# A change to a kernel

A Trainium2 kernel in raw Bass. Each change is traced through the code before it is run; then its result is given, and at the end why.

## The inputs

From the reference program:

~~~python
D_MODEL = 1024
BATCH = 1
SEQ = 256
DEPTH = 2
N_MIXERS = 2
N_META = 16
GDN_HEADS = 8
GDN_HEAD_DIM = 128
GDN_WIDTH = GDN_HEADS * GDN_HEAD_DIM
GDN_CONV = 4
CHUNK = 64
META_PAD = (-N_META) % CHUNK
SC_WIDTH = D_MODEL
SC_CONV = 3
D_FF = 2816
FFN_CONV = 3
N_LAYERS_A = (DEPTH + 1) // 2
N_LAYERS_B = DEPTH // 2
ALPHA = (2.0 * DEPTH) ** 0.25
BETA_INIT = (8.0 * DEPTH) ** -0.25
LN_EPS = 1e-5
RMS_EPS = 1e-6
L2_EPS = 1e-6
Q_BLOCK = 128
P_DIM = 256
MLA_HEADS = 8
MLA_NOPE = 64
MLA_ROPE = 32
MLA_V = 64
Q_LORA = 256
KV_LORA = 256
ROPE_BASE = 10000.0
SB_HEADS = 8
SB_DIM = 64
FOX_HEADS = 16
FOX_DIM = 64
D_FF_2 = ((-(-8 * D_MODEL // 3)) + 255) // 256 * 256
DEEPNORM_ALPHA = (2.0 * DEPTH) ** 0.25
DEEPNORM_BETA = (8.0 * DEPTH) ** -0.25
N_EVEN = (DEPTH + 1) // 2
N_ODD = DEPTH // 2
IN_A = Q_LORA + KV_LORA + MLA_ROPE
IN_B = 3 * SB_HEADS * SB_DIM
IN_C = 3 * FOX_HEADS * FOX_DIM + FOX_HEADS
MIX_A = MLA_HEADS * MLA_V + SB_HEADS * SB_DIM
def setup_inputs(seed=0):
    out = dict(first_inputs(seed))
    for name, value in second_inputs(seed + 1).items():
        if name != "x":
            out[name + "_2"] = value
    return out
def setup_inputs(seed=0):
    import zlib
    import numpy as np
    out = dict(_drawn_inputs(seed))
    spreads = {}
    factors = {'a_norm': 8.0, 'a_q_norm_2': 8.0, 'a_kv_norm_2': 8.0, 'ple_b_gate_2': 8.0}
    for name, (base, spread) in spreads.items():
        noise = np.random.default_rng([zlib.crc32(name.encode()), seed]).standard_normal(out[name].shape)
        drawn = base * np.exp(spread * noise) if base else spread * noise
        out[name] = __import__('jax').numpy.asarray(drawn.astype(out[name].dtype))
    for name, factor in factors.items():
        out[name] = (out[name] * factor).astype(out[name].dtype)
    return out
~~~

## The kernel

This version passes the check below. Parts that the changes do not touch are left out, as marked.

~~~python
from contextlib import ExitStack
import numpy as np
import concourse.bass as bass
from concourse import mybir
F32 = mybir.dt.float32
F32R = mybir.dt.float32r
ALU = mybir.AluOpType
ACT = mybir.ActivationFunctionType
AX = mybir.AxisListType.X
P = 128
D = 1024
KT = D // P
SEQ, META = 256, 16
L = SEQ + META
# ... lines 15 to 19 left out
SUB = 16
# ... lines 21 to 43 left out
_CONST_B = [("mla_mask", 384), ("fox_mask", 384), ("sb_mask", P), ("neg_tri", P), ("neg_ones", P),
            ("rope", SEQ), ("sel", 16)]
def _columns(names):
    at, n = {}, 0
    for name, c in names:
        at[name] = n
# ... lines 50 to 70 left out
X_SETS = ["h0", "gdn", "ln0", "ln1", "b", "ln2", "ln3", "x3", "att", "ln4", "ln5", "ple", "fox", "ln6", "ln7"]
# ... lines 72 to 96 left out
Q_PART = [slice(0, META + CH), slice(META + CH, L)]
PART = [slice(0, N_MIX - CH), slice(N_MIX - CH, N_MIX)]
# ... lines 99 to 104 left out
def build(nc, w, h0, par, ca, cb, cs, pin, out):
    with ExitStack() as ctx:
        sems = {}
        def S(name):
            if name not in sems:
                sems[name] = ctx.enter_context(nc.semaphore(name))
            return sems[name]
        def sb(name, shape, dt=F32, where=ctx):
            return where.enter_context(nc.sbuf_tensor(name, shape, dt))
# ... lines 114 to 119 left out
        x_hi = sb("x_hi", [P, KT, L], F32R)
        x_lo = sb("x_lo", [P, KT, L], F32R)
# ... lines 122 to 136 left out
        def C(name, rows=slice(0, P), n=None):
            n = dict(_CONST_A)[name] if n is None else n
            if CA[name] < 2 * P:
                return con[rows, CA[name]:CA[name] + n]
            return con_g[rows, CA[name] - 2 * P:CA[name] - 2 * P + n]
# ... lines 142 to 174 left out
            v_new, v_new0, v_wide = T[:, 0:8, :], T[:, 16, :], T[:, 8:16, :]
            scratch = X[:, :, :].rearrange("p a n -> p (a n)")
            e_own, y_own = [scratch[:, i:i + 272].rearrange("p (a n) -> p a n", n=SUB) for i in (0, PROB * P - 272)]
            BETA, NEG_G, TO_END, E_G, SS, K_SCALE, K_DEC, K_NORM, NEG_E = range(9)
        cv = sb("cv", [P, 2, N_MIX])
        sl = sb("sl", [P, 2, N_MIX])
        av = sb("av", [P, 2, N_MIX])
        con_b = sb("con_b", [P, NCB])
        p_hi = sb("p_hi", [P, 2, 2, SEQ], F32R)
        p_lo = sb("p_lo", [P, 2, 2, SEQ], F32R)
        smx = sb("smx", [P, 4, 384])
# ... lines 186 to 192 stand in the diff
            a_hi = sb("a_hi", [P, FT, N_FFN0], F32R, where=ffn)
            a_lo = sb("a_lo", [P, FT, N_FFN0], F32R, where=ffn)
            tu = sb("tu", [P, 2, L], where=ffn)
            tg = sb("tg", [P, 2, L], where=ffn)
        with ExitStack() as mix:
            yb_hi = sb("yb_hi", [P, KT, N_B], F32R, where=mix)
            yb_lo = sb("yb_lo", [P, KT, N_B], F32R, where=mix)
        with ExitStack() as ple:
            pp = sb("pp", [P, KT, SEQ], where=ple)
        with ExitStack() as att:
            c_hi = sb("c_hi", [P, 4, SEQ], F32R, where=att)
# ... lines 204 to 210 left out
            v_s, v_m = [sq[:, :, :].rearrange("p a n -> p (a n)")[:, 1024 * i:1024 * i + 1024].rearrange("p (i n) -> p i n", i=2) for i in range(2)]
            with ExitStack() as early:
                y3_hi = sb("y3_hi", [P, KT, SEQ], F32R, where=early)
                y3_lo = sb("y3_lo", [P, KT, SEQ], F32R, where=early)
            rem_s = sb("rem_s", [P, 2, 384], where=att)
            att_s = sb("att_s", [P, 2, 384], where=att)
            q_t = sb("q_t", [P, 8, SEQ], where=att)
        with ExitStack() as fox:
            q_f = sb("q_f", [P, 16, SEQ], F32R, where=fox)
            k_f = sb("k_f", [P, 16, SEQ], F32R, where=fox)
            k_fl = sb("k_fl", [P, 16, SEQ], F32R, where=fox)
# ... lines 222 to 229 stand in the diff
        def CBv(name, rows=slice(0, P)):
            return con_b[rows, CB[name]:CB[name] + dict(_CONST_B)[name]]
        block = ctx.enter_context(nc.Block())
        def proj_out(gate, j):
            pair = (misc[2], misc[3]) if j == 0 else (acc[(gate + 2) % RING], acc[(gate + 3) % RING])
            return [pair[m // 2][:, (m % 2) * SEQ:(m % 2) * SEQ + SEQ] for m in range(4)]
        def v_banks(g):
            first = U["f_v"] + 2 * g
            return [acc[first % RING], acc[(first + 1) % RING]]
        def halves_of(pair):
            return [pair[m // 2][:, (m % 2) * SEQ:(m % 2) * SEQ + SEQ] for m in range(4)]
# ... lines 241 to 255 left out
        def block_of(n):
            return C("heads").unsqueeze(1).unsqueeze(3).to_broadcast([P, n, 8, SUB])
        def one_head(base, hd, sign=0):
            at, rows = (0, slice(0, 40)) if base == 0 else (8, slice(64, P))
            return pick[rows, 16 * sign + at + hd:16 * sign + at + hd + 1].to_broadcast([rows.stop - rows.start, P])
# ... lines 261 to 263 left out
        def _(sp):
            sp.dma_start(raw[:, 0, :], w[0]).then_inc(S("raw0"), 16)
            for half in range(2):
                sp.dma_start(h[:, 4 * half:4 * half + 4, :], h0[:, 4 * half:4 * half + 4, :]).then_inc(S(f"h0_in{half}"), 16)
# ... lines 268 to 294 left out
        def at(t, j, cols=slice(None)):
            return t[:, j, cols] if isinstance(j, int) else t[:, bass.ds(j, 1), cols].rearrange("p a n -> p (a n)")
        @block.tensor
        def _(pe):
# ... lines 299 to 306 left out
            def panels(u0, n, N, x_set=None, x=(x_hi, x_lo)):
# ... lines 308 to 320 left out
            def first_pair(u0, N, x_set, order, released, x=(x_hi, x_lo), between=None):
                hi, lo = X_HI_BEFORE[x_set], X_LO_BEFORE[x_set]
                for i, k in enumerate(order):
                    c = slice(k * P, k * P + P)
                    for q, u in enumerate((u0, u0 + 1)):
                        if i == 0:
                            pe.wait_ge(S("lo_ready"), u + 1)
                            pe.wait_ge(S("acc_used"), released + q if released < u0 else u0)
                            pe.wait_ge(S("x_hi"), hi + 1)
                        elif q == 0:
                            pe.wait_ge(S("x_hi"), hi + i + 1)
# ... lines 332 to 356 left out
            def spin(n, o):
                for _ in range(n):
                    pe.matmul(o[:, 0:512], spun[:, :], spun[:, :].unsqueeze(1).to_broadcast([P, 4, P]), start=True, stop=True)
# ... lines 360 to 369 left out
            def row_stage(n, N, operand):
# ... lines 371 to 375 left out
                def ready(u, k):
# ... lines 377 to 379 left out
                    else:
                        pe.wait_ge(S("x_ready"), k + (X_LO_BEFORE[("gdn", "b", "att", "fox")[n // 2]] + 1))
# ... lines 382 to 410 left out
            def mixed(k, N):
                return x_hi[:, M_ORDER[k], 0:N], x_lo[:, M_ORDER[k], 0:N]
            def hidden(k, N):
                return at(a_hi, k, slice(0, N)), at(a_lo, k, slice(0, N))
            def tile_of_x(k, N):
                return x_hi[:, k, 0:N], x_lo[:, k, 0:N]
# ... lines 417 to 427 left out
            for k in range(KT):
                pe.wait_ge(S("x_ready"), 4 * (k // 2) + 4) if k < 4 else pe.wait_ge(S("x_low"), k // 2 - 1)
                c = slice(k * P, k * P + P)
                mm = three(acc[U["ba"] % RING][:, 0:L], w_hi[:, U["ba"] % RING, c], w_lo[:, U["ba"] % RING, c], x_hi[:, k, 0:L], x_lo[:, k, 0:L], k == 0, k == KT - 1)
# ... lines 432 to 439 left out
            def decay(b):
                o = take(f"decay{b}")
                pe.matmul(o[:, 0:512], masks[:, 0, :], masks[:, 1, :].unsqueeze(1).to_broadcast([P, 4, P]), start=True, stop=False)
# ... lines 443 to 456 left out
            def square_sums(name, cols):
                o = take(name)
                for j in range(HEADS_A):
                    mm = pe.matmul(o[0:8, 0:cols.stop - cols.start], col_sum(j, 8), sq[:, j, cols], start=(j == 0), stop=(j == HEADS_A - 1))
# ... lines 461 to 582 left out
            for n in range(5):
                if n == 0:
                    pe.wait_ge(S("y_set"), 1)
                elif n == 1:
                    pe.wait_ge(S("y_mid_set"), 1)
                elif n == 3:
                    pe.wait_ge(S("y_set"), 2)
                turned(f"xb{n}", [Y[:, p, :] for p in range(4 * n, min(4 * n + 4, PROB))])
            for lv in LEVELS:
# ... lines 592 to 600 left out
                elif lv == 5:
# ... lines 602 to 678 left out
            def tokens(u0, tiles, xh, xl, banks):
                n = tiles // 2
                for j in range(n):
# ... lines 682 to 684 left out
                    for i in range(2):
                        for kk in range(2):
                            k = 2 * j + kk
                            wc = slice(kk * 512, kk * 512 + 512)
                            tk = slice(i * P, i * P + P)
                            o = banks[i][:, 0:512]
                            f, l = k == 0, k == tiles - 1
                            pe.matmul(o, xh[:, k, tk], w_hi[:, slot, wc], start=f, stop=False)
                            pe.matmul(o, xl[:, k, tk], w_hi[:, slot, wc], start=False, stop=False)
                            mm = pe.matmul(o, xh[:, k, tk], w_lo[:, slot, wc], start=False, stop=l)
# ... lines 695 to 725 left out
            pe.wait_ge(S("c_ready"), 2)
            four(U["m_ukn"], c_hi[:, 0:2, :], c_lo[:, 0:2, :], halves_of(misc[2:4]))
            pe.wait_ge(S("acc_used"), U["m_sbv"])
            pe.wait_ge(S("c_ready"), 4)
            four(U["m_uq"], c_hi[:, 2:4, :], c_lo[:, 2:4, :], halves_of(acc[0:2]))
            four(U["m_uq"] + 1, c_hi[:, 2:4, :], c_lo[:, 2:4, :], halves_of(acc[2:4]))
            def scores_mla(hd):
                pe.wait_ge(S("q_rope"), hd // 4 + 1)
                o = misc[2]
                kq = (k_m[0:96, hd, :], q_m[0:96, hd, :])
                pe.matmul(o[:, 0:128], kq[1][:, 0:P], kq[0][:, 0:P], start=True, stop=True)
# ... lines 737 to 748 stand in the diff
                    if base + hd >= 2:
                        pe.wait_ge(S("sm_max"), base + hd - 1)
                    scores(hd).then_inc(S("sm_scores"), 1)
                def turn(hd):
                    g = base + hd
                    pe.wait_ge(S("sm_probs"), g + 1)
                    if g >= 2:
                        pe.wait_ge(S("sm_turned_copied"), g - 1)
                    o = misc[2 + hd % 2]
                    for j in range(3):
                        mm = pe.transpose(o[:, j * P:j * P + P], prob[:, g % 2, j * P:j * P + P], C("ident"))
                    mm.then_inc(S("sm_turned"), 1)
                def times_v(hd):
                    g = base + hd
                    pe.wait_ge(S("sm_turned_copied"), g + 1)
                    rows = slice(64 * (hd % 2), 64 * (hd % 2) + 64)
# ... lines 765 to 770 left out
                    pe.matmul(ob[rows, 0:256], v(0, hd), pT[:, 0:256], start=True, stop=False)
                    pe.matmul(ob[rows, 128:256], v(1, hd), pT[:, 256:384], start=False, stop=True).then_inc(S("pv_done"), 1)
# ... lines 773 to 790 left out
            def two_halves(ob, hd, v, weights):
                rows = slice(64 * (hd % 2), 64 * (hd % 2) + 64)
                pe.matmul(ob[rows, 0:256], v[:, 0, hd * 64:hd * 64 + 64], weights[:, 0:256], start=True, stop=False)
                return pe.matmul(ob[rows, 128:256], v[:, 1, hd * 64:hd * 64 + 64], weights[:, 256:384], start=False, stop=True)
# ... lines 795 to 812 left out
            def sb_sums(hd):
                pe.wait_ge(S("sb_rem"), hd + 1)
                o, rem = misc[hd % 2], rem_s[:, hd % 2, :]
                pe.matmul(o[:, 0:256], CBv("neg_tri"), rem[:, 0:256], start=False, stop=False, skip_group_check=True)
                pe.matmul(o[:, 128:256], CBv("neg_ones"), rem[:, 256:384], start=False, stop=False, skip_group_check=True)
                pe.matmul(o[:, 256:384], CBv("neg_tri"), rem[:, 256:384], start=False, stop=True, skip_group_check=True).then_inc(S("sb_sum"), 1)
# ... lines 819 to 844 left out
            def ffn_and_ple(i, n, up, dn, proj, gate):
                ups(n - 1, up, SEQ)
                row_stage(n, SEQ, hidden)
                pe.wait_ge(S("p_split"), 1)
                pe.wait_ge(S("acc_used"), dn + 2)
                four(proj, p_hi[:, i], p_lo[:, i], proj_out(gate, 0))
                pe.wait_ge(S("acc_used"), dn + 4)
                four(proj + 1, p_hi[:, i], p_lo[:, i], proj_out(gate, 1))
                first_pair(gate, SEQ + 2, f"ln{n}", LAST_ORDER[n], dn + 5, between=(n, SEQ))
                pe.wait_ge(S("acc_used"), gate)
                panels(gate + 2, 6, SEQ + 2)
            ffn_and_ple(0, 5, U["up2"], U["down2"], U["proj0"], U["gate0"])
            pair_by_tile(U["f_f"], SEQ, "ple", (yp_hi, yp_lo))
            panels(U["f_qk"] + 1, 9, SEQ, None, (yp_hi, yp_lo))
            mean_of_h(6, SEQ)
# ... lines 860 to 867 stand in the diff
            tokens(U["f_v"] + 4, KT, yp_hi, yp_lo, v_banks(1))
            pe.wait_ge(S("hm_set"), 7)
            o_base[0] = 8
            softmax_heads(16, 8, scores_fox, lambda i, hd: v_f[:, i, hd // 8, (hd % 8) * 64:(hd % 8) * 64 + 64])
            row_stage(6, SEQ, tile_of_x)
            ffn_and_ple(1, 7, U["up3"], U["down3"], U["proj1"], U["gate1"])
        @block.scalar
        def _(act):
            A = nc.scalar.activation
            def loaded(u, s):
                slot = s % RING
                act.wait_ge(S(f"raw{slot}"), (u - slot) * 4 + 16 if not isinstance(u, int) else 16 * (u // RING + 1))
                return slot
            def row_mean(u, s):
                if s in ROW_BASE:
# ... lines 883 to 885 left out
                    A(unused[:, :], raw[:, slot, :], ACT.Identity, scale=-1.0 / D, accum_out=negmean[:, slot:slot + 1]).then_inc(S("w_mean"), 1)
# ... lines 887 to 900 left out
            def layer_norm(n, N):
                u0, nk = U[ROWS[n]], ROW_UNITS[n]
                full = (nk - 8) // RING
                for j in range(2):
                    act.wait_ge(S("unit_done"), u0 + j + 1)
                    if j == 0:
                        g0 = PC[f"ln_b{n}"]
                        A(x_hi[:, :, N:N + 1], prm[:, g0:g0 + 8].unsqueeze(2), ACT.Copy).then_inc(S("b_hi"), 1)
# ... lines 909 to 921 left out
                for j, m in enumerate(LAST_ORDER[n]):
# ... lines 923 to 926 left out
                    A(x_hi[:, m, 0:N], r[:, m, 0:N], ACT.Copy, scale=par_col(f"ln_g{n}", m)).then_inc(S("x_hi"), 1)
# ... lines 928 to 932 left out
            def deviation(n, N):
                act.wait_ge(S("ln_var"), n + 1)
                A(std[:, 0, 0:N], misc[0][:, 0:N], ACT.Sqrt, bias=eps[:, 0:1], scale=1.0 / D).then_inc(S("ln_std"), 1)
            def gain_and_bias(n, which, k, N):
                act.wait_ge(S("ln_h1"), KT * which + k + 1)
                A(h[:, k, 0:N], h[:, k, 0:N], ACT.Identity, bias=par_col(f"ln_b{n}", k), scale=par_col(f"ln_g{n}", k)).then_inc(S("ln_h"), 1)
            def mean_read(c, N):
                act.wait_ge(S("h_mean"), c)
                A(hm[:, 0:N], misc[3][:, 0:N], ACT.Copy, scale=1.0 / D).then_inc(S("hm_set"), 1)
# ... lines 942 to 946 left out
            for k in range(4):
                act.wait_ge(S(f"h0_in{k // 2}"), 16)
                A(x_hi[:, 2 * k:2 * k + 2, :], h[:, 2 * k:2 * k + 2, :], ACT.Copy).then_inc(S("x_hi"), 1)
# ... lines 950 to 963 left out
            A(gt[:, 1, :], gt[:, 0, :], ACT.Exp, scale=-1.0).then_inc(S("gate_act"), 1)
# ... lines 965 to 969 left out
            A(rows_a[top, :], gt[top, 1, :], ACT.Exp, scale=-1.0).then_inc(S("gate_act"), 1)
            ahead(U["ba"], U["ba"])
            def first_tap(j):
# ... lines 973 to 976 left out
                A(conv_a[:, j % 2, :], acc[u % RING][:, 0:L], ACT.Copy, scale=one_of(j * 4 + 3, "a_conv")).then_inc(S("tap0"), 1)
# ... lines 978 to 994 left out
            A(col[:, E_G, :], col[:, NEG_G, :], ACT.Exp, scale=-1.0)
# ... lines 996 to 1009 left out
            A(hm[:, 0:L], o[:, 0:L], ACT.Copy, scale=1.0 / D).then_inc(freed("mean"), 1)
# ... lines 1011 to 1031 left out
            def scaled(name, dst, kind, which):
                o = bank_of(act, name)
                for i, (j, p) in enumerate(which):
                    a = A(dst[:, j, :], o[:, P * i:P * i + P], ACT.Copy, scale=col[:, kind, p:p + 1])
# ... lines 1036 to 1081 left out
            A(x_hi[:, :, PART[0]], r[:, :, PART[0]], ACT.Copy).then_inc(S("x_hi_early"), 1)
            for i in range(2):
                act.wait_ge(S("o_gated"), i + 2)
                A(x_hi[:, 4 * i:4 * i + 4, PART[1]], r[:, 4 * i:4 * i + 4, PART[1]], ACT.Copy).then_inc(S("x_hi"), 4)
# ... lines 1086 to 1090 left out
            def up_phase(u0, N, conv):
                base = ups[0] * FT
                cbase = sum(up_conv[:ups[0]]) * FT
                def pair(u, s, j, last=False):
# ... lines 1095 to 1100 left out
                    if conv is not None:
                        M = N - 2
                        A(cv[:, par, 0:M], tu[:, par, 0:M], ACT.Copy, scale=par_col(conv, j * 3)).then_inc(S("ffn_tap0"), 1)
# ... lines 1104 to 1151 left out
            def yb_high(k):
                act.wait_ge(S("b_done"), k + 1)
                A(yb_hi[:, k, 0:N_B], r[:, k, 0:N_B], ACT.Copy).then_inc(S("x_hi"), 1)
# ... lines 1155 to 1165 left out
            A(mask_r[:, 0, :], CBv("sb_mask"), ACT.Copy)
# ... lines 1167 to 1171 left out
            def x3_high(k):
# ... lines 1173 to 1175 left out
                else:
                    act.wait_ge(S("ln_times"), k - 3)
                    a = A(y3_hi[:, k, :], r[:, k, 0:SEQ], ACT.Identity, scale=par_col("ln_g3", k), bias=par_col("ln_b3", k))
                a.then_inc(S("x_hi"), 1)
            for j in range(5):
# ... lines 1181 to 1185 left out
                elif j < 4:
# ... lines 1187 to 1192 left out
            def c_deviation(j):
                act.wait_ge(S("c_sum"), j + 1)
                A(std[:, j, 0:SEQ], misc[1 + j][:, 0:SEQ], ACT.Sqrt, bias=eps[:, 1:2], scale=1.0 / 256).then_inc(S("c_std"), 1)
            def c_high(j):
                act.wait_ge(S("c_normed"), j + 1)
                A(c_hi[:, j, :], normed(j), ACT.Copy, scale=par_col("kv_norm" if j < 2 else "q_norm", j % 2)).then_inc(S("c_hi"), 1)
            act.wait_ge(S("acc_used"), U["m_sbqk"])
            for j in range(8):
# ... lines 1201 to 1203 left out
                if j < 4:
                    A(q_s[0:64, g, :], o[0:64, 0:SEQ], ACT.Copy, scale=0.125)
                    A(q_s[64:128, g + 1, :], o[64:128, 0:SEQ], ACT.Copy, scale=0.125).then_inc(S("s_hi"), 1)
                    A(q_s[64:128, g, :], o[0:64, 0:SEQ], ACT.Copy, scale=0.125)
                    A(q_s[0:64, g + 1, :], o[64:128, 0:SEQ], ACT.Copy, scale=0.125).then_inc(S("s_read"), 1)
# ... lines 1209 to 1236 left out
            def exponents(g):
# ... lines 1238 to 1240 left out
                A(prob[:, pb, 0:128], smx[:, pb, 0:128], ACT.Exp, bias=stat[:, pb, 0, 0:1], scale=-1.0, accum_out=stat[:, pb, 1, 0:1])
                A(prob[:, pb, 128:384], smx[:, pb, 128:384], ACT.Exp, bias=stat[:, pb, 0, 1:2], scale=-1.0,
                  accum_out=stat[:, pb, 1, 1:2]).then_inc(S("sm_exp"), 1)
            def softmax_heads(n, base, ob):
                for hd in range(n):
# ... lines 1246 to 1252 left out
                    elif hd == 4:
# ... lines 1254 to 1265 left out
            def o_high(m, ob, pvs):
                act.wait_ge(S("pv_done"), pvs)
                A(x_hi[:, ob + m, 0:SEQ], acc[m % 4][:, 0:SEQ], ACT.Copy).then_inc(S("x_hi"), 1)
            def mla_exp(hd):
# ... lines 1270 to 1273 left out
                A(prob[:, pb, 0:128], smx[:, pb, 0:128], ACT.Exp, bias=stat[:, pb, 0, 0:1], scale=-1.0, accum_out=stat[:, pb, 1, 0:1])
                A(prob[:, pb, 128:384], smx[:, pb, 128:384], ACT.Exp, bias=stat[:, pb, 0, 1:2], scale=-1.0, accum_out=stat[:, pb, 1, 1:2]).then_inc(S("sm_exp"), 1)
            def mla_high(m):
                act.wait_ge(S("pv_done"), 2 * m + 2)
                A(x_hi[:, m, 0:SEQ], acc[2 + m % 2][:, 0:SEQ], ACT.Copy).then_inc(S("x_hi"), 1)
            def sb_soft(hd):
# ... lines 1280 to 1285 left out
                A(z, z, ACT.Exp, scale=-1.0).then_inc(S("sb_exp"), 1)
# ... lines 1287 to 1293 left out
            def sb_high(m):
                act.wait_ge(S("sb_pv"), 2 * m + 2)
                A(x_hi[:, 4 + m, 0:SEQ], acc[m % 2][:, 0:SEQ], ACT.Copy).then_inc(S("x_hi"), 1)
# ... lines 1297 to 1305 left out
                    sb_att(i)
                if 1 <= i < 5:
                    row_mean(U["m_out"] + i, U["m_out"] + i)
                if i >= 2 and i % 2 == 0:
                    sb_high(i // 2 - 1)
                if i >= 3 and i % 2:
                    mla_high(i // 2 - 1)
            mla_high(3)
            act.wait_ge(S("hi_ready"), U["m_out"] + RING)
            x_hi_n[0] += 8
            layer_norm(4, SEQ)
            def y_copy(k):
# ... lines 1318 to 1325 stand in the diff
                    u = proj + j
                    act.wait_ge(S("unit_done"), u + 1)
                    ahead(u, u)
                    if i == 1 and j == 0:
                        act.wait_ge(S("ple_h"), KT)
                    for m in range(4):
                        a = A(pp[:, 4 * j + m, :], proj_out(gate, j)[m], ACT.Copy)
                    a.then_inc(S("acc_used"), 1)
                deviation(n, SEQ)
                def gain_and_bias(k):
                    act.wait_ge(S("ln_h1"), KT * (4 + 2 * i) + k + 1)
                    A(h[:, k, 0:SEQ], h[:, k, 0:SEQ], ACT.Identity, bias=par_col(f"ln_b{n}", k), scale=par_col(f"ln_g{n}", k)).then_inc(S("ln_h"), 1)
# ... lines 1338 to 1353 left out
            for k in range(KT - 2, KT):
                y_copy(k)
            ahead(U["gate0"] + KT - 1, U["gate0"] + KT - 1)
            x_hi_n[0] += KT
            u = U["f_f"]
            act.wait_ge(S("unit_done"), u + 1)
            A(fl[0:16, 0, :], acc[u % RING][0:16, 0:SEQ], ACT.Identity, bias=prm[0:16, PC["b_f"]:PC["b_f"] + 1]).then_inc(S("acc_used"), 1)
            ahead(u, u)
            for j in range(16):
                u = U["f_qk"] + j
                act.wait_ge(S("unit_done"), u + 1)
                o, g = acc[u % RING], 2 * (j % 8)
# ... lines 1366 to 1371 stand in the diff
                    A(k_f[64:128, g, :], o[0:64, 0:SEQ], ACT.Copy)
                    A(k_f[0:64, g + 1, :], o[64:128, 0:SEQ], ACT.Copy).then_inc(S("f_read"), 1)
                ahead(u, u)
                if j == 1:
                    act.preload_act_table_set("natural_log_exp_and_others")
                    act.wait_ge(S("acc_used"), U["f_f"] + 1)
                    A(fl[0:16, 1, :], fl[0:16, 0, :], ACT.Abs).then_inc(S("f_act"), 1)
                elif j == 2:
                    act.wait_ge(S("f_act"), 1)
                    A(fl[0:16, 1, :], fl[0:16, 1, :], ACT.Exp, scale=-1.0).then_inc(S("f_act"), 1)
# ... lines 1382 to 1388 stand in the diff
                elif j == 10:
                    mean_read(6, SEQ)
            def values_copied(g):
                act.wait_ge(S("unit_done"), U["f_v"] + 4 * g + 4)
                act.wait_ge(S("acc_used"), U["f_v"] + 4 * g)
                for half in range(2):
                    A(v_f[:, half, g, :], v_banks(g)[half][:, :], ACT.Copy).then_inc(S("acc_used"), 2)
            for g in range(2):
                for j in range(4):
                    u = U["f_v"] + 4 * g + j
                    if g == 0 or j < 3:
                        act.wait_ge(S("unit_done"), u + 1)
# ... lines 1401 to 1410 left out
        def _(dve):
# ... lines 1412 to 1429 left out
            def layer_norm(n, N, off):
# ... lines 1431 to 1448 left out
                V.tensor_tensor(x_lo[:, :, N:N + 1], prm[:, g0:g0 + 8].unsqueeze(2), x_hi[:, :, N:N + 1].bitcast(F32), ALU.subtract)
                def low(j):
                    m = LAST_ORDER[n][j]
                    dve.wait_ge(S("x_hi"), x_hi_n[0] + j + 1)
                    V.scalar_tensor_tensor(out=x_lo[:, m, 0:N], in0=r[:, m, 0:N], scalar=par_col(f"ln_g{n}", m), in1=x_hi[:, m, 0:N].bitcast(F32), op0=ALU.mult, op1=ALU.subtract).then_inc(S("x_ready"), 1)
# ... lines 1454 to 1479 left out
            for k in (0, 2):
                dve.wait_ge(S("x_hi"), k // 2 + 1)
                V.tensor_tensor(x_lo[:, k:k + 2, :], h[:, k:k + 2, :], x_hi[:, k:k + 2, :].bitcast(F32), ALU.subtract).then_inc(S("x_ready"), 4)
# ... lines 1483 to 1492 left out
            def spread(dst, rows, src):
                n = rows.stop - rows.start
                return V.tensor_tensor(dst[rows, :].rearrange("p (a n) -> p a n", a=8), src[rows, CHUNK[0]].unsqueeze(1).to_broadcast([n, 8, META]),
                                       C("spread", rows).rearrange("p (a n) -> p a n", a=8), ALU.mult)
# ... lines 1497 to 1534 left out
            def halves(dst, i, base, src):
# ... lines 1536 to 1551 left out
            halves(slice(0, L), 1, 64, rows_b[64:72, :])
# ... lines 1553 to 1599 left out
            V.tensor_copy(y_own, C("own").unsqueeze(1).to_broadcast([P, PROB, SUB]))
            own_block(4).then_inc(S("own_set"), 1)
            dve.wait_ge(S("own_set"), 1)
            for j in range(SUB - 1):
# ... lines 1604 to 1606 left out
                link(V.tensor_tensor(o, y_own[:, :, j:j + 1].to_broadcast([P, PROB, n]), o, ALU.mult))
# ... lines 1608 to 1611 left out
            for g in (0, 2):
                n = GROUPS[g].stop - GROUPS[g].start
                V.tensor_tensor(by_block(Y[:, GROUPS[g], :]), y_own[:, GROUPS[g], :].unsqueeze(2).to_broadcast([P, n, 8, SUB]), block_of(n), ALU.mult).then_inc(S("y_set"), 1)
            def masked(lv, g):
# ... lines 1616 to 1619 left out
                V.tensor_tensor(T[:, GROUPS[g], :].rearrange("p a (b two n) -> p a b two n", two=2, n=1 << lv),
                                o.unsqueeze(3).to_broadcast([P, n, nb, 2, 1 << lv]), mask.unsqueeze(1).to_broadcast([P, n, nb, 2, 1 << lv]), ALU.mult).then_inc(freed(f"mx{lv}.{g}"), 1)
# ... lines 1622 to 1628 left out
            for lv in LEVELS:
# ... lines 1630 to 1644 left out
                elif lv == 5:
# ... lines 1646 to 1653 left out
            def values(v):
# ... lines 1655 to 1657 left out
                V.tensor_tensor(v_beta[:, ps, :], o[:, :].rearrange("p (a n) -> p a n", a=4), col[:, K_NORM, ps].unsqueeze(2).to_broadcast([P, 4, P]), ALU.mult).then_inc(freed(f"vt{v}"), 1)
            def q_sums(part):
                o = bank_of(dve, f"ss_q{part}")
                cols = Q_PART[part]
                V.tensor_scalar(q_eps[:, cols], o[top, 0:cols.stop - cols.start], 1e-6 * P, 1e-12 * P, ALU.mult, ALU.add).then_inc(freed(f"ss_q{part}"), 1)
# ... lines 1663 to 1665 left out
            V.tensor_tensor(v_wide, v_new0.unsqueeze(1).to_broadcast([P, 8, P]), C("heads").unsqueeze(2).to_broadcast([P, 8, P]), ALU.mult).then_inc(S("v_spread"), 1)
# ... lines 1667 to 1700 left out
            def variance_rows(part):
                o = bank_of(dve, f"ss{part}")
                cols = PART[part]
                V.scalar_tensor_tensor(out=o_rows[:, cols], in0=o[top, 0:cols.stop - cols.start], scalar=1.0 / P, in1=q_eps[:, OFF_MIX + cols.start:OFF_MIX + cols.stop],
# ... lines 1705 to 1707 left out
            def one_over_rows(part):
                dve.wait_ge(S("o_std"), part + 1)
                link(V.reciprocal(o_rows[:, PART[part]], o_rows[:, PART[part]]))
                halves(PART[part], 1, 0, o_rows[:, PART[part]]).then_inc(S("o_rows"), 1)
# ... lines 1712 to 1735 left out
            V.tensor_tensor(x_lo[:, :, PART[0]], r[:, :, PART[0]], x_hi[:, :, PART[0]].bitcast(F32), ALU.subtract)
# ... lines 1737 to 1740 left out
            for i in range(2):
                x_hi_n[0] += 4
                dve.wait_ge(S("x_hi"), x_hi_n[0])
                V.tensor_tensor(x_lo[:, 4 * i:4 * i + 4, PART[1]], r[:, 4 * i:4 * i + 4, PART[1]], x_hi[:, 4 * i:4 * i + 4, PART[1]].bitcast(F32), ALU.subtract).then_inc(S("x_ready"), 4)
            ups = [0]
            def up_phase(u0, N, conv):
# ... lines 1747 to 1752 left out
                def pair(u, s, j, last=False):
# ... lines 1754 to 1772 left out
                    elif s > u0:
# ... lines 1774 to 1792 left out
            def y_low(k):
                x_hi_n[0] += 1
                dve.wait_ge(S("x_hi"), x_hi_n[0])
# ... lines 1796 to 1828 left out
            def rope(dst, ps):
                n = ropes[0]
                a, b = rope_t[rope_rows, 0, :], rope_t[rope_rows, 1, :]
                V.tensor_tensor(a, ps[swap_rows, 0:SEQ], CBv("rope", swap_rows), ALU.mult)
                V.tensor_tensor(b, ps[rope_rows, 0:SEQ], CBv("rope", rope_rows), ALU.mult).then_inc(S("rope_parts"), 1)
# ... lines 1834 to 1856 left out
            for k in X3_ORDER:
                x_hi_n[0] += 1
                dve.wait_ge(S("x_hi"), x_hi_n[0])
# ... lines 1860 to 1884 left out
            for j in range(8):
# ... lines 1886 to 1888 left out
                even, odd = (slice(0, 64), slice(64, 128)) if j < 4 else (slice(64, 128), slice(0, 64))
# ... lines 1890 to 1895 left out
                V.scalar_tensor_tensor(out=lo[odd, g + 1, :], in0=o[64:128, 0:SEQ], scalar=c, in1=hi[64:128, g + 1, :].bitcast(F32), op0=ALU.mult, op1=ALU.subtract).then_inc(S("acc_used"), 1)
# ... lines 1897 to 1906 left out
            def q_ropes(j):
                q, t = q_m[:, 4 * j:4 * j + 4, :], q_t[:, 4 * j:4 * j + 4, :]
                def turn(rows):
                    return CBv("rope", rows).unsqueeze(1).to_broadcast([32, 4, SEQ])
# ... lines 1911 to 1915 left out
            for i in range(2):
                for odd in range(2):
                    v = V.tensor_copy(k_m[0:64, 4 * i + odd:4 * i + odd + 3:2, :], misc[2 + i][64 * odd:64 * odd + 64, :].rearrange("p (a n) -> p a n", a=2))
# ... lines 1919 to 1921 left out
            def smallest(hd, base, scale, mask):
# ... lines 1923 to 1926 left out
                for cols, j in ((slice(0, 128), 0), (slice(128, 384), 1)):
                    v = V.tensor_tensor_reduce(out=smx[:, pb, cols], in0=misc[hd % 2][:, cols], in1=mask[:, cols], scale=-scale, scalar=3.0e38, op0=ALU.add, op1=ALU.min, accum_out=stat[:, pb, 0, j:j + 1])
# ... lines 1929 to 1935 left out
            def softmax_heads(n, base, scale, mask, ob):
                for hd in range(n + 1):
                    if 2 <= hd < n:
                        smallest(hd, base, scale, mask)
# ... lines 1940 to 1945 left out
            def o_low(m, ob):
                x_hi_n[0] += 1
                dve.wait_ge(S("x_hi"), x_hi_n[0])
                V.tensor_tensor(x_lo[:, ob + m, 0:SEQ], acc[m % 4][:, 0:SEQ], x_hi[:, ob + m, 0:SEQ].bitcast(F32), ALU.subtract).then_inc(S("o_split"), 1)
            def mla_max(hd):
# ... lines 1951 to 1954 left out
                for cols, j in ((slice(0, 128), 0), (slice(128, 384), 1)):
                    v = V.tensor_tensor_reduce(out=smx[:, pb, cols], in0=misc[2][:, cols], in1=CBv("mla_mask")[:, cols], scale=-96.0 ** -0.5, scalar=3.0e38, op0=ALU.add, op1=ALU.min, accum_out=stat[:, pb, 0, j:j + 1])
# ... lines 1957 to 1969 left out
            def mixed_low(tile, bank):
                x_hi_n[0] += 1
                dve.wait_ge(S("x_hi"), x_hi_n[0])
                V.tensor_tensor(x_lo[:, tile, 0:SEQ], bank[:, 0:SEQ], x_hi[:, tile, 0:SEQ].bitcast(F32), ALU.subtract).then_inc(S("o_split"), 1)
# ... lines 1974 to 2007 left out
            def ffn_and_ple(i, n, up, dn, proj, gate):
# ... lines 2009 to 2020 left out
                def low_of(k):
                    if i == 0:
                        dve.wait_ge(S("x_hi"), X_HI_BEFORE["ple"] + k + 1)
# ... lines 2024 to 2036 left out
                        low_of(m - 2)
                gated(KT - 1)
                low_of(KT - 2)
                low_of(KT - 1)
                ahead(gate + KT - 1, gate + KT - 1)
                dve.wait_ge(S("ple_h"), KT * (i + 1))
            ffn_and_ple(0, 5, U["up2"], U["down2"], U["proj0"], U["gate0"])
            x_hi_n[0] += KT
            ahead(U["f_f"], U["f_f"])
            for j in range(16):
                u = U["f_qk"] + j
                o, g = acc[u % RING], 2 * (j % 8)
# ... lines 2049 to 2058 stand in the diff
                if j == 4:
                    dve.wait_ge(S("f_act"), 3)
                    link(V.scalar_tensor_tensor(out=fl[0:16, 2, :], in0=fl[0:16, 0, :], scalar=0.0, in1=fl[0:16, 1, :], op0=ALU.min, op1=ALU.subtract))
# ... lines 2062 to 2070 stand in the diff
                ahead(U["f_v"] + j, U["f_v"] + j)
                if 4 <= j < 6:
                    smallest(j - 4, 8, 1.0, CBv("fox_mask"))
                if j == 6:
                    divided(8)
            softmax_heads(16, 8, 1.0, CBv("fox_mask"), 0)
            dve.wait_ge(S("o_split"), 16)
            dve.sem_inc(S("x_ready"), KT)
            layer_norm(6, SEQ, 0)
            ffn_and_ple(1, 7, U["up3"], U["down3"], U["proj1"], U["gate1"])
        @block.gpsimd
        def _(pool):
            pool.sem_inc(S("a_ready"), 2)
            G = nc.gpsimd
            def squares(n, N):
                order = LAST_ORDER[n]
                for j in range(1, KT):
# ... lines 2088 to 2090 left out
                    G.tensor_tensor(hs[:, 0:N], (sq[:, order[0]] if j == 1 else hs)[:, 0:N], sq[:, order[j], 0:N], ALU.add).then_inc(S("sq_added"), 1)
# ... lines 2092 to 2094 left out
            def keep(n, k, N):
                G.tensor_tensor(h[:, k, 0:N], r[:, k, 0:N], rstd[:, 0:N], ALU.mult).then_inc(S("ln_h1"), 1)
                pool.wait_ge(S("ln_h1"), KT * kept[0] + k + 1)
                G.tensor_scalar(h[:, k, 0:N], h[:, k, 0:N], par_col(f"ln_g{n}", k), par_col(f"ln_b{n}", k), ALU.mult, ALU.add).then_inc(S("ln_h"), 1)
# ... lines 2099 to 2101 left out
            def add_up(c, j, N):
                if j:
                    pool.wait_ge(S("h_added"), 7 * c + j)
                a = G.tensor_tensor(hs[:, 0:N], (hs if j else h[:, 0])[:, 0:N], h[:, j + 1, 0:N], ALU.add)
# ... lines 2106 to 2109 left out
            def centre(c, j, N):
                if j == 0:
                    pool.wait_ge(S("hm_set"), c + 1)
                G.tensor_tensor(h[:, j, 0:N], h[:, j, 0:N], hm[:, 0:N], ALU.subtract).then_inc(S("h_centred"), 1)
# ... lines 2114 to 2118 left out
            def low_parts(i, n, N, M):
                for j in range(FT):
                    if j < KT // 2:
                        for k in (2 * j, 2 * j + 1):
                            G.tensor_tensor(h[:, k, 0:N], r[:, k, 0:N], rstd[:, 0:N], ALU.mult).then_inc(S("ln_h1"), 1)
# ... lines 2124 to 2127 left out
                    G.tensor_tensor(a_lo[:, j, 0:M], av[:, j % 2, 0:M], a_hi[:, j, 0:M].bitcast(F32), ALU.subtract).then_inc(S("a_ready"), 1)
# ... lines 2129 to 2132 left out
            for half in range(2):
                pool.wait_ge(S(f"h0_in{half}"), 16)
            for k in (4, 6):
                pool.wait_ge(S("x_hi"), k // 2 + 1)
                G.tensor_tensor(x_lo[:, k:k + 2, :], h[:, k:k + 2, :], x_hi[:, k:k + 2, :].bitcast(F32), ALU.subtract).then_inc(S("x_low"), 1)
            pool.wait_ge(S("con_in"), 16)
            pool.wait_ge(S("con_g_in"), 16)
            G.tensor_copy(masks[:, 0, :], C("ident"))
            G.tensor_copy(masks[:, 1, :], C("causal"))
            G.tensor_copy(pick[:, :], C("pick"))
            G.tensor_copy(masks[:, 2, :], C("meta")).then_inc(S("masks_set"), 1)
            for j in range(HEADS_A):
                pool.wait_ge(S("kqv_silu"), j + 1)
                G.tensor_tensor(sq[:, j, :], kqv[:, j, :], kqv[:, j, :], ALU.mult).then_inc(S("k_squared"), 1)
# ... lines 2147 to 2149 left out
            def pack(i, j0):
                G.tensor_copy(packed[:, i, :].rearrange("p (a n) -> p a n", a=8), kqv[:, j0:j0 + 8, CHUNK[0]]).then_inc(S("packed"), 1)
            pack(0, 0)
            was_read(pool, "ss_k")
            def square_q(j):
                pool.wait_ge(S("kqv_silu"), 8 + j + 1)
                G.tensor_tensor(sq[:, j, :], kqv[:, 8 + j, :], kqv[:, 8 + j, :], ALU.mult).then_inc(S("q_squared"), 1)
            for j in range(3):
                square_q(j)
            for b in range(5):
                ps = slice(4 * b - 3, 4 * b + 1) if b else slice(0, 1)
                was_read(pool, f"kk{b}")
                G.tensor_tensor(by_block(Y[:, ps, :]), by_block(E[:, ps, :]), block_of(ps.stop - ps.start), ALU.mult).then_inc(S("e_masked"), 1)
            square_q(3)
            def z_low(i):
# ... lines 2165 to 2167 left out
                G.tensor_tensor(w_lo[:, u % RING, :], raw[:, u % RING, :], w_hi[:, u % RING, :].bitcast(F32), ALU.subtract).then_inc(S("lo_ready"), 1)
# ... lines 2169 to 2171 left out
            G.tensor_tensor(by_block(Y[:, GROUPS[1], :]), y_own[:, GROUPS[1], :].unsqueeze(2).to_broadcast([P, 6, 8, SUB]), block_of(6), ALU.mult).then_inc(S("y_mid_set"), 1)
# ... lines 2173 to 2183 left out
            for k in range(KT):
                G.tensor_tensor(h[:, k, 0:N_FFN0], r[:, k, 0:N_FFN0], rstd[:, 0:N_FFN0], ALU.mult).then_inc(S("ln_h1"), 1)
# ... lines 2186 to 2191 left out
            for k in range(4, KT):
                G.tensor_tensor(r[:, k, 0:SEQ], r[:, k, 0:SEQ], rstd[:, 0:SEQ], ALU.mult).then_inc(S("ln_times"), 1)
            for k in range(4, KT):
                pool.wait_ge(S("ln_times"), k - 3)
                G.tensor_scalar(h[:, k, 0:SEQ], r[:, k, 0:SEQ], par_col("ln_g3", k), par_col("ln_b3", k), ALU.mult, ALU.add).then_inc(S("ln_h"), 1)
            G.memset(q_sl[:, :, :].bitcast(F32), 0.0).then_inc(S("q_sl_zero"), 1)
            for k in range(4):
                pool.wait_ge(S("ln_scaled"), k + 1)
                G.tensor_scalar(h[:, k, 0:SEQ], r[:, k, 0:SEQ], par_col("ln_b3", k), None, ALU.add).then_inc(S("ln_h"), 1)
# ... lines 2201 to 2204 left out
            G.tensor_copy(k_m[64:96, :, :], rope_t[64:96, 0, :].unsqueeze(1).to_broadcast([32, 8, SEQ])).then_inc(S("k_rope"), 1)
# ... lines 2206 to 2209 left out
            def turn(rows):
                return CBv("rope", rows).unsqueeze(1).to_broadcast([32, 4, SEQ])
# ... lines 2212 to 2216 left out
            G.tensor_tensor(t[rope_rows], q[swap_rows], turn(swap_rows), ALU.mult).then_inc(S("q_turned"), 1)
            pool.wait_ge(S("q_turned"), 1)
            G.tensor_tensor(q[rope_rows], q[rope_rows], turn(rope_rows), ALU.mult).then_inc(S("q_turned"), 1)
            pool.wait_ge(S("q_turned"), 2)
            G.tensor_tensor(q[rope_rows], q[rope_rows], t[rope_rows], ALU.add).then_inc(S("q_rope"), 1)
            for n in range(2):
                squares(4 + 2 * n, SEQ)
                low_parts(2 + n, 4 + 2 * n, SEQ, SEQ)
                squares(5 + 2 * n, SEQ)
                for k in range(KT):
                    G.tensor_tensor(h[:, k, 0:SEQ], r[:, k, 0:SEQ], rstd[:, 0:SEQ], ALU.mult).then_inc(S("ln_h1"), 1)
                kept[0] += 1
                if n == 0:
# ... lines 2230 to 2237 stand in the diff
def _constants():
    p, f = np.arange(P)[:, None], np.arange(P)[None, :]
    a = np.zeros((P, NCA), np.float32)
    def put(into, cols, name, value):
        into[:, cols[name]:cols[name] + value.shape[1]] = value
    full = f
    put(a, CA, "ident", np.eye(P))
    put(a, CA, "ones", np.ones((P, P)))
    put(a, CA, "spread", (p % 32 == f // META) * 1.0)
    put(a, CA, "heads", (p // META == np.arange(8)[None, :]) * 1.0)
    put(a, CA, "groups", (p // 32 == np.arange(4)[None, :]) * 1.0)
# ... lines 2249 to 2256 left out
    rows = np.stack([f // SUB * SUB + j == p for j in range(SUB - 1)], 1).astype(np.float32)
# ... lines 2258 to 2263 left out
    put(b, CB, "fox_mask", np.concatenate([causal, zero, causal], 1))
    past = np.where(p < full, 0.0, NEG)
    put(b, CB, "sb_mask", past)
    put(b, CB, "neg_tri", -1.0 * (p >= full))
    put(b, CB, "neg_ones", -np.ones((P, P)))
    dim = 32
    inv = (1.0 / (np.float32(10000.0) ** (np.arange(0, dim, 2, dtype=np.float32) / np.float32(dim)))).astype(np.float32)
    ang = np.arange(SEQ, dtype=np.float32)[None, :] * inv[:, None]
    cos, sin = np.cos(ang).astype(np.float32), np.sin(ang).astype(np.float32)
    rope = np.zeros((P, SEQ), np.float32)
    rope[64:96] = np.concatenate([cos, cos])
    rope[96:128] = np.concatenate([-sin, sin])
# ... lines 2276 to 2283 stand in the diff
    w = np.zeros((NU, P, D), np.float32)
    def panel(u, m):
        t = np.zeros((D, P), np.float32)
        t[:, :m.shape[1]] = m
        w[u] = t.reshape(KT, P, P).transpose(1, 0, 2).reshape(P, D)
    def panels(name, m, first=0, step=1):
        for j in range(m.shape[1] // P):
            panel(U[name] + first + step * j, m[:, j * P:j * P + P])
    def wide(u, m):
        w[u] = m.reshape(2, P, 512).transpose(1, 0, 2).reshape(P, D)
    ain = v["a_w_in"][0]
# ... lines 2295 to 2303 left out
    def rows(name, m):
        w[U[name]:U[name] + m.shape[0] // P] = m.reshape(-1, P, D)
    rows("a_out", v["a_w_out"][0])
# ... lines 2307 to 2319 left out
    rows("b_out", v["b_w_out"][0])
# ... lines 2321 to 2343 left out
    rows("f_out", v["c_w_out_2"][0])
# ... lines 2345 to 2366 left out
    for at in (64, 96):
# ... lines 2368 to 2391 left out
~~~

## The check

Each version is built for the chip and then run in the instruction-level simulator with its race detector on. The run must end, and the outputs must be finite and agree with the reference within bounds. A version can fail by a data race, a semaphore race, a deadlock, NaN or inf, wrong values, a read of memory that it has not written, or a refusal by the build. The simulator fills memory that was never written with NaN and refuses most reads of bytes that still belong to an earlier tile.

## Change 1, to the kernel above

~~~diff
--- before.py
+++ after.py
@@ -186,7 +186,6 @@
         p_raw = smx[:, :, :].rearrange("p a n -> p (a n)")[:, 0:1024].rearrange("p (i k n) -> p i k n", i=2, k=2)
         prob = sb("prob", [P, 2, 384])
         probT = sb("probT", [P, 2, 384])
-        sel_r = sb("sel_r", [P, 16 * P], F32R)
         mask_r = sb("mask_r", [P, 2, P], F32R)
         stat = sb("stat", [P, 2, 3, 2])
         with ExitStack() as ffn:
@@ -222,8 +221,13 @@
             dn = sb("dn", [P, SEQ], F32R, where=fox)
             yp_hi = sb("yp_hi", [P, KT, SEQ], F32R, where=fox)
             yp_lo = sb("yp_lo", [P, KT, SEQ], F32R, where=fox)
+            q_late = sb("q_late", [P, 8, SEQ], F32R, where=fox)
             v_f = sq[:, :, :].rearrange("p a n -> p (a n)")[:, 0:2048].rearrange("p (i g n) -> p i g n", i=2, g=2)
         fl = r[:, 0:5, 0:SEQ]
+        def q_d(hd, rows=slice(0, P), cols=slice(0, SEQ)):
+            if hd < 8:
+                return (x_hi if hd < 4 else x_lo)[rows, 4 + hd % 4, cols]
+            return q_late[rows, hd - 8, cols]
         up_conv = [1, 1, 0, 0]
         def normed(j):
             return (prob, probT)[j // 2][:, j % 2, 0:SEQ]
@@ -737,12 +741,9 @@
                 return pe.matmul(o[:, 128:384], kq[1][:, P:SEQ], kq[0][:, 0:SEQ], start=True, stop=True)
             def scores_fox(hd):
                 o = misc[hd % 2]
-                q, k, kl = q_f[:, hd, :], k_f[:, hd, :], k_fl[:, hd, :]
-                sel = sel_r[:, hd * P:hd * P + P]
                 for tk, cols, n in ((slice(0, P), slice(0, 128), P), (slice(P, SEQ), slice(128, 384), SEQ)):
-                    pe.matmul(o[:, cols], q[:, tk], k[:, 0:n], start=True, stop=False)
-                    pe.matmul(o[:, cols], q[:, tk], kl[:, 0:n], start=False, stop=False)
-                    mm = pe.matmul(o[:, cols], sel, dn[:, 0:n], start=False, stop=True)
+                    pe.matmul(o[:, cols], q_f[:, hd, tk], k_f[:, hd, 0:n], start=True, stop=False)
+                    mm = pe.matmul(o[:, cols], q_d(hd, cols=tk), k_fl[:, hd, 0:n], start=False, stop=True)
                 return mm
             def softmax_heads(n, base, scores, v):
                 def score(hd):
@@ -860,8 +861,8 @@
             panels(U["f_qk"] + 10, 6, SEQ, None, (yp_hi, yp_lo))
             pe.wait_ge(S("acc_used"), U["f_v"] - 2)
             tokens(U["f_v"], KT, yp_hi, yp_lo, v_banks(0))
-            pe.wait_ge(S("dn_ready"), 1)
-            pe.wait_ge(S("sel_set"), 1)
+            pe.wait_ge(S("sel_set"), 6)
+            pe.wait_ge(S("dn_spread"), 2)
             pe.wait_ge(S("acc_used"), U["f_v"])
             for hd in range(2):
                 scores_fox(hd).then_inc(S("sm_scores"), 1)
@@ -1318,8 +1319,6 @@
                 act.wait_ge(S("ple_h"), k + 1)
                 A(yp_hi[:, k, 0:SEQ], h[:, k, 0:SEQ], ACT.Copy).then_inc(S("x_hi"), 1)
             def ffn_and_ple(i, n, up, dn, proj, gate):
-                if i == 0:
-                    A(sel_r[:, :].rearrange("p (a n) -> p a n", a=16), CBv("sel").unsqueeze(2).to_broadcast([P, 16, P]), ACT.Copy).then_inc(S("sel_set"), 1)
                 up_phase(up, SEQ, None)
                 layer_norm(n, SEQ)
                 for j in range(2):
@@ -1366,6 +1365,8 @@
                 if j < 8:
                     A(q_f[0:64, g, :], o[0:64, 0:SEQ], ACT.Copy, scale=0.125)
                     A(q_f[64:128, g + 1, :], o[64:128, 0:SEQ], ACT.Copy, scale=0.125).then_inc(S("f_hi"), 1)
+                    A(q_d(g, slice(0, 64)), o[0:64, 0:SEQ], ACT.Copy, scale=0.125)
+                    A(q_d(g + 1, slice(64, 128)), o[64:128, 0:SEQ], ACT.Copy, scale=0.125).then_inc(S("f_read"), 1)
                 else:
                     A(k_f[0:64, g, :], o[0:64, 0:SEQ], ACT.Copy)
                     A(k_f[64:128, g + 1, :], o[64:128, 0:SEQ], ACT.Copy).then_inc(S("f_hi"), 1)
@@ -1382,7 +1383,7 @@
                 elif j == 3:
                     act.wait_ge(S("f_act"), 2)
                     A(fl[0:16, 1, :], fl[0:16, 1, :], ACT.Ln, bias=1.0).then_inc(S("f_act"), 1)
-                elif j == 9:
+                elif j == 7:
                     act.wait_ge(S("dcum"), 1)
                     act.wait_ge(S("fox_zero"), 1)
                     A(dn[0:16, :], fl[0:16, 4, :], ACT.Copy).then_inc(S("dn_hi"), 1)
@@ -2049,10 +2050,7 @@
                 hi, lo, c = (q_f, q_f, 0.125) if j < 8 else (k_f, k_fl, 1.0)
                 even, odd = (slice(64, 128), slice(0, 64)) if j < 8 else (slice(0, 64), slice(64, 128))
                 dve.wait_ge(S("f_hi"), j + 1)
-                if j == 8:
-                    dve.wait_ge(S("fox_zero"), 1)
-                if j >= 8:
-                    dve.wait_ge(S("f_read"), j - 7)
+                dve.wait_ge(S("f_read"), j + 1)
                 V.scalar_tensor_tensor(out=lo[even, g, :], in0=o[0:64, 0:SEQ], scalar=c, in1=hi[0:64, g, :].bitcast(F32), op0=ALU.mult, op1=ALU.subtract)
                 V.scalar_tensor_tensor(out=lo[odd, g + 1, :], in0=o[64:128, 0:SEQ], scalar=c, in1=hi[64:128, g + 1, :].bitcast(F32), op0=ALU.mult, op1=ALU.subtract).then_inc(S("acc_used"), 1)
                 ahead(u, u)
@@ -2062,9 +2060,8 @@
                 elif j == 5:
                     link(V.memset(fl[0:16, 0, :], 1.0))
                     link(V.tensor_tensor_scan(fl[0:16, 3, :], fl[0:16, 0, :], fl[0:16, 2, :], 0.0, ALU.mult, ALU.add))
-                elif j == 6:
                     V.tensor_scalar(fl[0:16, 4, :], fl[0:16, 3, :], -1.0, None, ALU.mult).then_inc(S("dcum"), 1)
-                elif j == 10:
+                elif j == 8:
                     dve.wait_ge(S("dn_hi"), 1)
                     V.tensor_tensor(dn[32:48, :], fl[0:16, 4, :], dn[0:16, :].bitcast(F32), ALU.subtract).then_inc(S("dn_ready"), 1)
             for j in range(8):
@@ -2230,8 +2227,19 @@
                     pool.wait_ge(S("ple_h"), KT)
                     for j in range(KT - 1):
                         add_up(6, j, SEQ)
-                    G.memset(k_fl[:, :, :].bitcast(F32), 0.0)
                     G.memset(dn[:, :].bitcast(F32), 0.0).then_inc(S("fox_zero"), 1)
+                    pool.wait_ge(S("fox_zero"), 1)
+                    halves = ((0, slice(64, 128)), (1, slice(0, 64)))
+                    for odd, half in halves:
+                        for a, (tiles, n) in ((0, (x_hi[half, 4 + odd:8:2, 0:SEQ], 2)), (4, (x_lo[half, 4 + odd:8:2, 0:SEQ], 2)), (8, (q_late[half, odd:8:2, :], 4))):
+                            G.tensor_copy(tiles, CBv("sel", half)[:, a + odd:a + 2 * n:2].unsqueeze(2).to_broadcast([64, n, SEQ])).then_inc(S("sel_set"), 1)
+                    pool.wait_ge(S("sel_set"), 6)
+                    pool.wait_ge(S("dn_ready"), 1)
+                    for odd, half in halves:
+                        if odd:
+                            pool.wait_ge(S("dn_spread"), 1)
+                        G.tensor_copy(k_fl[half, odd:16:2, :], dn[0:64, :].bitcast(F32).unsqueeze(1).to_broadcast([64, 8, SEQ])).then_inc(S("dn_spread"), 1)
+                    pool.wait_ge(S("dn_spread"), 2)
                     pool.wait_ge(S("x_ready"), X_LO_BEFORE["ple"] + KT)
                     for j in range(KT):
                         centre(6, j, SEQ)
@@ -2276,8 +2284,8 @@
     put(b, CB, "rope", rope)
     sel = np.zeros((P, 16))
     for hd in range(16):
-        sel[hd, hd] = 1.0
-        sel[32 + hd, hd] = 1.0
+        for row in (0, 32, 64, 96):
+            sel[row + hd, hd] = 1.0
     put(b, CB, "sel", sel)
     return a, b, rows
 def _stream(v):
~~~

### Trace

1. The diff in order.
 - `sel_r` ([P, 2048] F32R, 8192 bytes per partition) goes.
 - `q_late` ([P, 8, 256] F32R) joins the `fox` stack. `q_d` maps heads 0-3 to `x_hi` tiles 4-7, 4-7 to `x_lo` tiles 4-7, and 8-15 to `q_late`.
 - `scores_fox` drops from three matmuls to two per span, in `misc[hd % 2]`.
 - PE waits `sel_set` 6 and `dn_spread` 2 in place of `dn_ready` and `sel_set` 1.
 - ACT loses the `sel_r` fill, gains two `q_d` copies with `f_read` for j < 8, and moves the `dn` copy from j 9 to j 7.
 - DVE waits `f_read` j+1 on every trip and loses its `fox_zero` wait; `dcum` moves to j 5 and `dn_ready` to j 8.
 - Pool drops the `k_fl` memset, then writes selector halves and spreads `dn` into `k_fl`.
 - The constant `sel` gains rows 64+hd and 96+hd.

2. Space: does `q_late` overflow? It is 8*256*4 = 8192 bytes, the size of the removed permanent `sel_r`. The fox total is therefore unchanged, and the `ffn`, `mix`, `ple` and `att` stages shrink by 8192. No peak rises.

3. Is the algebra the same? For even head 0, `q_f[0:64]` holds q high and `q_f[64:128]` q low, while `k_f` holds k high in both halves. The first matmul gives qhi·khi + qlo·khi. In the second, rows 0:64 are q high against k low; rows 64:128 are the selector against `dn[0:64]`. `dn` rows 0:16 and 32:48 land on `k_fl` rows 64:80 and 96:112, which match `sel[64 + hd, hd]` and `sel[96 + hd, hd]`. For head 1 the spread lands on rows 0:64, matching `sel[hd, hd]` and `sel[32 + hd, hd]`. Rows 16:32 and 48:64 of `dn` are zero from the memset, as are the selector rows there. The same four terms remain, with q scaled 0.125 and `dn` unscaled as before.

4. Are the strided selector slices right? With odd 0 and a 0, `x_hi[64:128, 4:8:2]` is tiles 4, 6 and columns `0:4:2` are heads 0, 2. With a 4, `x_lo` tiles 4, 6 take columns 4, 6. With a 8, `q_late[.., 0:8:2]` takes columns 8, 10, 12, 14. For odd 1 the tiles are 5, 7 and `1:8:2`, the columns 1, 3, then 5, 7, then 9, 11, 13, 15. Six copies, each with an increment, reach `sel_set` 6. Shapes agree: [64, n, 256] on both sides.

5. Who fills every byte that `q_d` and `k_fl` supply? ACT at j = 0 writes `q_d(0, 0:64)` and `q_d(1, 64:128)`; at j = 7, g = 14, it writes heads 14 and 15, `q_late` tiles 6 and 7. Pool fills the opposite halves. For `k_fl`, DVE at j >= 8 writes rows 0:64 of g and 64:128 of g+1, while Pool writes rows 64:128 of `0:16:2` and 0:64 of `1:16:2`. The halves are disjoint and complete, so losing the memset leaves no unwritten row.

6. May Pool overwrite `x_hi`/`x_lo` tiles 4-7 while the gate matmuls still read them? `panels(gate + 2, 6, SEQ + 2)` reads the default x pair. Pool passes `pool.wait_ge(S("ple_h"), KT)` first; DVE's `gated(KT - 1)` is the last of the eight and consumes the last gate unit's result. Its body is left out, but the count of KT after the eighth is visible in `dve.wait_ge(S("ple_h"), KT * (i + 1))`. Proj reads `p_hi`/`p_lo`, and the units after the gates use `yp_hi`, `yp_lo`. ACT's own `q_d` writes follow `unit_done` of an `f_qk` unit, later in PE order. The Trainium skill's tensor engine page states that matmuls complete in program order, so that read is finished too. Selector writes stop at column SEQ, clear of the bias columns.

7. Do the fox outputs overwrite `q_d` too soon? `o_high` writes `x_hi[:, m]` after `pv_done`. Tile 4 is the pair of heads 8 and 9; score matmuls of heads 0-7 precede those products on PE. `x_lo` tile 4 is written by `o_low` after that `x_hi`. The same holds for tiles 5-7. The selector writes reach ACT through `sel_set`, PE and `pv_done`, so the write after write is ordered also.

8. PSUM sharing for j < 8: ACT now reads bank `o` after `f_hi`. Could DVE read that bank at the same time? `dve.wait_ge(S("f_read"), j + 1)` stands before both DVE reads, and ACT increments once per trip: 1 at j 0, 8 at j 7, 9 at j 8 from the existing k branch, 16 at j 15. The PSUM page makes simultaneous ScalarE and VectorE reads of one bank an error; this wait separates them. `acc_used` comes from the last DVE read, so the bank is reissued after both readers.

9. The removed `fox_zero` wait on DVE: does `dn[32:48]` still follow the memset? DVE waits `dn_hi`, ACT raised it after `act.wait_ge(S("fox_zero"), 1)`, so it follows. `k_fl` no longer has a memset to order against. One earlier tenant of its region, `a_lo`, was read by PE before the `f_qk` unit that ACT and DVE await.

10. The `dcum` move: at j 5 `link` wraps the memset and the scan, and `tensor_scalar` comes next. The vector page warns that a same-engine read after write is not safe by itself. The body of `link` is left out; the previous pair memset then scan had the same dependence on `fl[0]` and used it to order them, so it orders the scan before this reader by the same call. `fl[4]` then carries the negated sum from `fl[3]`, and its write raises `dcum`.

11. Deadlock? ACT j 7 needs `dcum` from DVE j 5 (needing `f_hi` 6 and `f_read` 6, already raised) and `fox_zero`, which Pool raises after `ple_h` and `add_up`, before any new wait on the others. DVE j 8 needs `f_hi` 9 and `dn_hi`, both raised by ACT by trip 8. Pool then gets `dn_ready`, raises `dn_spread` 1 and 2, and goes on to `centre`, which needs `hm_set` from ACT j 10. That needs PE's mean, whose Pool sums are already done. PE's `dn_spread` wait stands after the `f_qk` panels and first `tokens`. No cycle forms.

12. Operand rules for Pool: all operands are SBUF. `dn[0:64]` into rows 64:128 starts both sides on 32-partition boundaries. The Pool page warns that consecutive Pool instructions do not order different cores. `dn`'s memset is followed by a wait on `fox_zero`, and the spread waits `dn_ready`, so cross-core reads are covered. The inner loop rebinds `n`, but nothing after it inside the `n == 0` branch uses `n`, and the outer `for` reassigns it. `halves` is local to this function.

13. Before PE reads: `acc_used` at `U["f_v"]` covers DVE's low parts, and through `f_read` 16 ACT's copies; `sel_set` 6 and `dn_spread` 2 cover Pool. The riskiest new access is the selector write into live `x_hi`/`x_lo`, closed by `ple_h` at KT. The forecast is a pass, with residual risk in the omitted bodies of `gated` and `link`.

Verdict before the run: it passes the check (chance of passing: 88 in 100).

### Result

The version passed the check. It also gave the right result on a Trainium2 chip.

## Why change 1 passed

A near version failed with a data race:

~~~text
RaceCondition: Serialization hazard (Pool instruction with Q7 core 4 writing SBUF partitions 64-79 then Pool instruction with Q7 core 0 writing SBUF partitions 64-79): the earlier instruction is Pool instruction #301 and engine Pool is only synchronized with Pool instructions through #300 when the current instruction issues; two Q7 cores both reading, or both writing, the same 16 SBUF partitions at the same time can corrupt data and hang the Pool engine (seen on trn2 hardware). Make the Pool engine wait for the earlier instruction's completion before it issues the current one.
Earlier instruction:
[cut]
~~~

From that version to this one:

~~~diff
--- before.py
+++ after.py
@@ -2229,11 +2229,16 @@
                         add_up(6, j, SEQ)
                     G.memset(dn[:, :].bitcast(F32), 0.0).then_inc(S("fox_zero"), 1)
+                    pool.wait_ge(S("fox_zero"), 1)
                     halves = ((0, slice(64, 128)), (1, slice(0, 64)))
                     for odd, half in halves:
                         for a, (tiles, n) in ((0, (x_hi[half, 4 + odd:8:2, 0:SEQ], 2)), (4, (x_lo[half, 4 + odd:8:2, 0:SEQ], 2)), (8, (q_late[half, odd:8:2, :], 4))):
                             G.tensor_copy(tiles, CBv("sel", half)[:, a + odd:a + 2 * n:2].unsqueeze(2).to_broadcast([64, n, SEQ])).then_inc(S("sel_set"), 1)
+                    pool.wait_ge(S("sel_set"), 6)
                     pool.wait_ge(S("dn_ready"), 1)
                     for odd, half in halves:
+                        if odd:
+                            pool.wait_ge(S("dn_spread"), 1)
                         G.tensor_copy(k_fl[half, odd:16:2, :], dn[0:64, :].bitcast(F32).unsqueeze(1).to_broadcast([64, 8, SEQ])).then_inc(S("dn_spread"), 1)
+                    pool.wait_ge(S("dn_spread"), 2)
                     pool.wait_ge(S("x_ready"), X_LO_BEFORE["ple"] + KT)
                     for j in range(KT):
~~~

The place most easily broken is the Pool block, where instructions on all 128 partitions meet instructions starting at partition 64. `G.memset(dn[:, :].bitcast(F32), 0.0)` starts at partition 0, so core 4 writes 64-79. The first selector copy, with `half` = `slice(64, 128)`, starts at 64, so core 0 writes 64-79. The tensors differ, but the partitions are the same.

The near version has no wait between them. Its message names core 4 then core 0 on 64-79, with Pool synchronized only through #300. The later one is an instruction that starts at partition 64, the first being that copy. The print is cut before it names #301: a full-height instruction ahead of the copy, either the memset or the last sum of `add_up`, since the printed `h_added` waits reach only the sum before that one. `pool.wait_ge(S("fox_zero"), 1)` makes Pool wait for the memset's completion. The deciding rule, that two cores must not write the same 16 partitions at once, comes from the message; the GPSIMD page adds that consecutive Pool instructions are no barrier between cores.

The reverse change comes when `centre` returns to all 128 partitions after the `k_fl` spreads; `pool.wait_ge(S("dn_spread"), 2)` stands there. No run shows which of the other added waits are individually needed. The kernel before the change had two full-height memsets here, both starting at partition 0, so each core kept its own partitions.

The trace in hindsight. The deciding step is 12, which reaches the cause partly: it quotes the core warning and the `fox_zero` wait but concludes "cross-core reads are covered". The near version's hazard was two cores writing partitions 64-79, not a stale read, and the shift of core numbering with start partition is absent. Step 13 therefore names the selector write as riskiest for another hazard, the one closed by `ple_h`.

Step 10 rests on the left-out `link`, step 6 on the left-out `gated`, and step 9 on unprinted earlier tenants of the `fox` region; the pass in the simulator and the right result on the chip show no fault from these.

To carry over. When a change adds Pool instructions on part of the partitions next to full-height ones, count the Q7 cores from each operand's start partition.
